# A change to a kernel

A Trainium2 kernel in raw Bass. Each change is traced through the code before it is run; then its result is given, and at the end why.

## The inputs

From the reference program:

~~~python
D_MODEL = 1024
BATCH = 1
SEQ = 512
DEPTH = 1
CHUNK = 64
GMLP_BLOCK = 128
GMLP_GROUPS = 4
GMLP_WIDTH = D_MODEL
GMLP_GROUP_DIM = GMLP_WIDTH // GMLP_GROUPS
SB_HEADS = 16
SB_HEAD_DIM = 64
SB_WIDTH = SB_HEADS * SB_HEAD_DIM
SB_QBLOCK = 128
D_FF = 2816
N_BRANCHES = 2
D_IN = 2 * GMLP_WIDTH + 3 * SB_WIDTH + N_BRANCHES * D_MODEL
EPS = 1e-6
HEAD_DIM = 64
N_SWA_HEADS = 8
N_SWA_KV = 2
WINDOW = 128
BLOCK = 128
N_DSA_HEADS = 4
N_IDX_HEADS = 4
IDX_DIM = 64
TOPK_MAX = 256
N_MEM_HEADS = 4
MEM_LEN = 256
N_BRANCH = 3
D_FF_2 = 4 * D_MODEL
ROPE_THETA = 10000.0
SWA_WIDTH = N_SWA_HEADS * HEAD_DIM
SWA_KV_WIDTH = N_SWA_KV * HEAD_DIM
DSA_WIDTH = N_DSA_HEADS * HEAD_DIM
MEM_WIDTH = N_MEM_HEADS * HEAD_DIM
IN_SPLITS = (SWA_WIDTH, SWA_KV_WIDTH, SWA_KV_WIDTH,
             DSA_WIDTH, HEAD_DIM, HEAD_DIM,
             N_IDX_HEADS * IDX_DIM, IDX_DIM, N_IDX_HEADS,
             MEM_WIDTH, N_BRANCH * D_MODEL)
D_IN_2 = sum(IN_SPLITS)
_drawn_inputs = setup_inputs
def setup_inputs(seed=0):
    out = dict(first_inputs(seed))
    for name, value in second_inputs(seed + 1).items():
        if name != "x":
            out[name + "_2"] = value
    return out
def setup_inputs(seed=0):
    import zlib
    import numpy as np
    out = dict(_drawn_inputs(seed))
    spreads = {}
    factors = {'b_gate': 4.069,
     'gmlp_ln_g': 3.45,
     'gmlp_ln_b': 3.111,
     'g_mix_2': 4.772,
     'b_gate_2': 28.043,
     'sinks_2': 64.0,
     'g_mem_2': 8.0,
     'g_mlp_2': 8.763,
     'g_final_2': 8.246}
    for name, (base, spread) in spreads.items():
        noise = np.random.default_rng([zlib.crc32(name.encode()), seed]).standard_normal(out[name].shape)
        drawn = base * np.exp(spread * noise) if base else spread * noise
        out[name] = __import__('jax').numpy.asarray(drawn.astype(out[name].dtype))
    for name, factor in factors.items():
        out[name] = (out[name] * factor).astype(out[name].dtype)
    return out
~~~

## The kernel

This version passes the check below. Parts that the changes do not touch are left out, as marked.

~~~python
from contextlib import ExitStack
import concourse.bass as bass
from concourse import mybir
from concourse.alu_op_type import AluOpType as ALU
ACT = mybir.ActivationFunctionType
AX = mybir.AxisListType
F32 = mybir.dt.float32
FR = mybir.dt.float32r
I32 = mybir.dt.int32
P = 128
BANK = 512
HD = 64
EPS = 1e-6
SCALE = HD ** -0.5
MASKED = -1e30
OUT_OF_REACH = -1e37
TAKEN = -3e38
ROUND = 1.5 * 2.0 ** 23
TWO_PI = (6.28125, 1.9350051879882812e-03, 3.0199159819567e-07)
PI = 3.1415925
CREDIT = ("pv_done", "wT_copied", "o_copied")
class Tally:
    def __init__(self):
        self.steps, self.i, self.per = dict.fromkeys(CREDIT, 1), None, {}
    def now(self, key, add=0):
        per = self.per.get(key, 0)
        return self.i * per + (self.steps.get(key, 0) + add) if per else self.steps.get(key, 0) + add
    def next(self, key, by=1):
        assert self.i is None or key in self.per, key
        self.steps[key] = self.steps.get(key, 0) + by
        return self.now(key)
    def unit(self):
        u = self.next("unit") - 1
        c, per = self.steps["unit"] - 1, self.per.get("unit", 0)
        assert per % 2 == 0
        landed = self.i * (16 * per) + 32 * (c // 2 + 1) if per else 32 * (c // 2 + 1)
        return u, c % 2, landed
    def loop(self, eng, turns, **per):
        return _Loop(self, eng, turns, per)
class _Loop:
    def __init__(self, tally, eng, turns, per):
        self.t, self.turns, self.per = tally, turns, per
        self.ctx = eng.Fori(0, turns)
    def __enter__(self):
        self.t.i, self.t.per = self.ctx.__enter__(), self.per
        self.before = dict(self.t.steps)
        return self.t.i
    def __exit__(self, *a):
        t = self.t
        if a[0] is None:
            made = {k: n - self.before.get(k, 0) for k, n in t.steps.items()}
            assert {k: n for k, n in made.items() if n} == self.per, (made, self.per)
            for k, n in self.per.items():
                t.steps[k] = self.before.get(k, 0) + n * self.turns
        t.i, t.per = None, {}
        return self.ctx.__exit__(*a)
def build(nc, A, out):
    D, S = A["x"].shape[2], A["x"].shape[1]
    KT, TT = D // P, S // P
    M_LEN = A["mem_2"].shape[1]
    PCOLS = 1732
    V_S, K_D, V_D, Q_I, K_I, W_I, Q_M = 640, 1024, 1088, 1152, 1408, 1472, 1476
    KDUP = PCOLS
    TILE_COLS = [0, 128, 256, 384, 768, 896, Q_I, Q_I + 128, Q_M, Q_M + 128] + [KDUP + P * j for j in range(4)]
    QS, QD, QI, QM, KS, KD, KI = 0, 4, 6, 8, 10, 12, 13
    ROWS = [("ff1_norm", 8), ("mix_norm", 8), ("ff2_norm", 8), ("g_mix_2", 8), ("g_mem_2", 8),
            ("g_mlp_2", 8), ("b_gate", 16), ("b_gate_2", 24)]
    COL = {name: sum(r for _, r in ROWS[:j]) for j, (name, _) in enumerate(ROWS)}
    NCOLS = sum(r for _, r in ROWS)
    HALVES_FF2, HALVES_MLP = 70, 138
    OB = [P * b * (b + 1) // 2 for b in range(TT)]
    ctx = ExitStack()
    with ctx:
        def sb(name, shape, dt=F32):
            return ctx.enter_context(nc.sbuf_tensor(name, shape, dt))
        def sem(name):
            return ctx.enter_context(nc.semaphore(name))
# ... lines 78 to 83 left out
        tmp = sb("tmp", [P, 2, 2, BANK])
# ... lines 85 to 88 left out
        before, after = wsT[:, 0, :], wsT[:, 1, :]
# ... lines 90 to 93 left out
        SS, VAR, REC, ROOT, NEW, R = (stat[:, 4 * j:4 * j + 4] for j in range(6))
# ... lines 95 to 99 left out
        def layout(gap, *tensors):
            with ExitStack() as c:
                if gap:
                    c.enter_context(nc.sbuf_tensor("gap_" + tensors[0][0], [P, gap], F32))
                return [c.enter_context(nc.sbuf_tensor(n, s, d)) for n, s, d in tensors]
# ... lines 105 to 122 left out
        rope_t, trig = layout(4 * T16, ("rope_t", [P, 4, 1280], F32), ("trig", [P, 7, TT * 32], F32))
        logits, pT, vals = layout(
            4 * T16, ("logits", [P, 1024], F32), ("pT", [P, 1024], F32), ("vals", [P, TT, 3 * HD], F32))
        mask, = layout(4 * T16 + 2048 + 3 * TT * HD, ("mask", [P, S], F32))
        oT, = layout(4 * T16 + 4096, ("oT", [P, 8, S], F32))
        o_hi, o_lo = layout(4 * T16, ("o_hi", [P, 8, S], FR), ("o_lo", [P, 8, S], FR))
        gates2, merged2 = layout(0, ("gates2", [P, 24, S], F32), ("merged2", [P, KT, S], F32))
        m2_hi, m2_lo = layout(0, ("m2_hi", [P, KT, S], FR), ("m2_lo", [P, KT, S], FR))
        flat = tmp[:, :, :, :].rearrange("p a b c -> p (a b c)")
        ang, turns, r_sin, r_cos, sin_t, cos_t, misc = (trig[:, j, :] for j in range(7))
        freq, pos_f = misc[:, 0:32], misc[:, 32:36]
        ps = ctx.enter_context(nc.psum_tensor("ps", [P, 8, BANK], F32))
        x_in = sem("x_in")
        const_in = sem("const_in")
        rows_in = sem("rows_in")
        raw_ready = [sem("raw_ready0"), sem("raw_ready1")]
        hi_ready = sem("hi_ready")
        lo_ready = sem("lo_ready")
        weights_used = sem("weights_used")
        half_ready = sem("half_ready")
        half_freed = sem("half_freed")
        prod_ready = sem("prod_ready")
        acthi_ready = sem("acthi_ready")
        operand_ready = sem("operand_ready")
        made = sem("made")
        masks_made = sem("masks_made")
        cols_tr = sem("cols_tr")
        cols_ready = sem("cols_ready")
        sq_ready = sem("sq_ready")
        var_ready = sem("var_ready")
        root_ready = sem("root_ready")
        xn_ready = sem("xn_ready")
        xn_used = sem("xn_used")
        out_ready = sem("out_ready")
        dve_step = sem("dve_step")
        vg_copied = sem("vg_copied")
        ln_ready = sem("ln_ready")
        mix_ready = sem("mix_ready")
        mix_copied = sem("mix_copied")
        pair_ready = sem("pair_ready")
        v_ready = sem("v_ready")
        z_ready = sem("z_ready")
        sig_ready = sem("sig_ready")
        masked_ready = sem("masked_ready")
        w_ready = sem("w_ready")
        wT_ready = sem("wT_ready")
        wT_copied = sem("wT_copied")
        pv_done = sem("pv_done")
        o_copied = sem("o_copied")
        trig_ready = sem("trig_ready")
        sin_ready = sem("sin_ready")
        rope_ready = sem("rope_ready")
        tr_ready = sem("tr_ready")
        tr_copied = sem("tr_copied")
        z_freed = sem("z_freed")
        iscore_ready = sem("iscore_ready")
        causal_ready = sem("causal_ready")
        logit_ready = sem("logit_ready")
        exp_ready = sem("exp_ready")
        prob_ready = sem("prob_ready")
        pT_ready = sem("pT_ready")
        pT_copied = sem("pT_copied")
        o_ready = sem("o_ready")
        stored = sem("stored")
        def kpn(name):
            return A[name][0].rearrange("(k p) n -> p k n", p=P)
        JOBS, CHOICE = [], []
        for b in range(TT):
            last = b == TT - 1
            if not last:
                JOBS += [("index", b + 1, c, P * (b + 2)) for c in range(2)]
                CHOICE += [0, 0]
            JOBS += [("window", b, c, P * min(b + 1, 2)) for c in range(2)]
            JOBS += [("chosen", b, c, P * (b + 1)) for c in range(2)] + [("memory", b, 0, M_LEN)]
            CHOICE += [0] * 5 if last else [3, 3, 3, 3, 4]
        EARLY = [0, 0, 1, 1, 1, 1, 1] + [0, 1, 1, 1, 1, 1, 1] + [0, 1, 1, 1, 1, 1, 1] + [1] * 5
        LATE = [0, 0, 1, 1, 1, 1, 0] + [0, 0, 1, 1, 1, 1, 1] + [0, 0, 1, 0, 1, 1, 1] + [1] * 5
        DONE = [8 + sum(EARLY[:j]) + sum(LATE[:j]) for j in range(len(JOBS) + 1)]
        GROUPS_BETWEEN = 6
        assert DONE[-1] == 8 * GROUPS_BETWEEN and all(8 * g in DONE for g in range(1, GROUPS_BETWEEN))
        def heads_of(kind, c):
            if kind in ("chosen", "index"):
                return [(2 * c + e, BANK * e) for e in range(2)]
            return [(4 * c + g, BANK * (g % 2) + 256 * (g // 2)) for g in range(4)]
        block = ctx.enter_context(nc.Block())
        @block.sync
        def _(sp):
            n = Tally()
            def unit(parts):
                u, slot, _ = n.unit()
                if n.i is not None or u >= 2:
                    sp.wait_ge(lo_ready, u - 1)
                for dst, src in parts(raw[:, slot]):
                    sp.dma_start(dst, src).then_inc(raw_ready[slot], 16)
            def slabs(w, k0, m, c0, width=BANK):
                a = (m + 1) // 2
                unit(lambda r: [(r[:, 0:a, 0:width], w[:, k0:k0 + a, bass.ds(c0, width)]),
                                (r[:, a:m, 0:width], w[:, k0 + a:k0 + m, bass.ds(c0, width)])])
            def gate_up(name, c0):
                gate, up = kpn(name + "_w_gate"), kpn(name + "_w_up")
                for k0 in (0, 4):
                    unit(lambda r: [(r[:, :, 0:256], gate[:, k0:k0 + 4, bass.ds(c0, 256)]),
                                    (r[:, :, 256:512], up[:, k0:k0 + 4, bass.ds(c0, 256)])])
            def groups(name, turns, c0, width=BANK, k0=0, kt=KT):
                w = kpn(name)
                with n.loop(sp, turns, unit=kt // 4) as i:
                    for k in range(k0, k0 + kt, 4):
                        slabs(w, k, 4, i * width + c0, width)
            def ffn(name, first):
                down = kpn(name + "_w_down")
                if first:
                    gate_up(name, 0)
                with n.loop(sp, 8 - first, unit=2) as i:
                    gate_up(name, i * 256 + 256 * first)
                groups(name + "_w_down", 2, 0, kt=16)
                with n.loop(sp, 3, unit=2) as i:
                    gate_up(name, i * 256 + 2048)
                with n.loop(sp, 2, unit=2) as i:
                    for k0 in (16, 19):
                        slabs(down, k0, 3, i * BANK)
            for t in range(TT):
                sp.dma_start(x[:, t, :], A["x"][0, t * P:(t + 1) * P, :]).then_inc(x_in, 16)
            ffn("ff1", 1)
            groups("w_in", 2, 1024)
            groups("w_in", 4, 2048)
            groups("w_in", 2, 4096)
            groups("w_in", 2, 0)
            groups("w_in", 2, 5120)
            groups("w_branch_a", 2, 0)
            groups("w_in", 2, 6144)
            groups("w_branch_b", 2, 0)
            groups("w_out", 2, 0)
            ffn("ff2", 0)
# ... lines 256 to 273 left out
        def _(pool):
# ... lines 275 to 295 left out
            n.next("half_freed", 30 + 28)
            pool.wait_ge(half_freed, n.now("half_freed"))
            pool.memset(before, 1.0).then_inc(made, 1)
            pool.memset(after, 0.0).then_inc(made, 1)
            pool.wait_ge(made, 5)
            pool.affine_select(out=before, in_=before, compare_op=ALU.is_gt, fill=0.0, base=0,
                               pattern=[[-1, P]], channel_multiplier=1).then_inc(made, 1)
            pool.affine_select(out=after, in_=after, compare_op=ALU.is_gt, fill=1.0, base=0,
                               pattern=[[-1, P]], channel_multiplier=1).then_inc(made, 1)
            pool.wait_ge(made, 7)
            def stage_qk(to, tile):
                pool.tensor_copy(to[:, 0, :], qT[:, tile(1), :]).then_inc(pair_ready, 1)
                pool.tensor_copy(to[:, 1, :], kT[:, tile(1), :]).then_inc(pair_ready, 1)
            def stage_v(to, tile):
                pool.wait_ge(pv_done, n.now("pv_done"))
                pool.tensor_copy(to[:, 2, :].rearrange("p (t c) -> p t c", t=TT),
                                 v_tok[:, :, tile(P)]).then_inc(v_ready, 1)
            def diagonals(hh):
                for b in range(TT):
                    pool.wait_ge(sig_ready, n.next("sig_ready"))
                    w = beta[:, hh, OB[b] + P * b:OB[b] + P * b + P]
                    pool.tensor_tensor(w, w, before, ALU.mult).then_inc(masked_ready, 1)
# ... lines 318 to 340 left out
            pool.wait_ge(masks_made, 1)
            pool.affine_select(out=swa_mask, in_=swa_mask, compare_op=ALU.is_ge, fill=MASKED, base=P,
                               pattern=[[-1, 2 * P]], channel_multiplier=1).then_inc(masks_made, 1)
            pool.wait_ge(masks_made, 2)
            pool.affine_select(out=swa_mask, in_=swa_mask, compare_op=ALU.is_gt, fill=MASKED, base=0,
                               pattern=[[1, 2 * P]], channel_multiplier=-1).then_inc(masks_made, 1)
            pool.wait_ge(rope_ready, 1)
            pool.memset(mask[:, 0:P], 0.0).then_inc(masks_made, 1)
            pool.wait_ge(masks_made, 4)
            pool.affine_select(out=mask[:, 0:P], in_=mask[:, 0:P], compare_op=ALU.is_ge, fill=MASKED, base=0,
                               pattern=[[-1, P]], channel_multiplier=1).then_inc(causal_ready, 1)
            for b in range(1, TT):
                pool.wait_ge(iscore_ready, n.next("iscore_ready"))
                diag = flat[:, P * b:P * b + P]
                pool.affine_select(out=diag, in_=diag, compare_op=ALU.is_ge, fill=OUT_OF_REACH, base=0,
                                   pattern=[[-1, P]], channel_multiplier=1).then_inc(causal_ready, 1)
            pool.wait_ge(half_freed, HALVES_MLP)
            pool.dma_start(rows[:], A["g_final_2"].partition_broadcast(P)).then_inc(rows_in, 16)
        @block.tensor
        def _(pe):
            n = Tally()
            def three(out_, w, a, weights_first, first, last):
                (wh, wl), (ah, al) = w, a
                for j, (p, q) in enumerate(((wh, ah), (wh, al), (wl, ah))):
                    lhs, rhs = (p, q) if weights_first else (q, p)
                    mm = pe.matmul(out_, lhs, rhs, start=first and j == 0, stop=last and j == 2)
                return mm
            def group(act, units, weights_first, width=BANK, first_group=False, operands=()):
                k, kt = 0, sum(units)
                for j, m in enumerate(units):
# ... lines 371 to 374 left out
                    for s in range(m):
                        for b in range(4):
                            if k == 0 and b in (0, 2) and not first_group:
                                pe.wait_ge(half_freed, n.now("half_freed", -1 if b == 0 else 0))
                            wc = slice(b * P, (b + 1) * P) if weights_first else slice(0, width)
                            ac = slice(0, S) if weights_first else slice(b * P, (b + 1) * P)
# ... lines 381 to 389 left out
            def groups(turns, act, units, weights_first, width=BANK, new=()):
                operands = fresh(*new)
                with n.loop(pe, turns, unit=len(units), half_freed=2):
                    group(act, units, weights_first, width, operands=operands)
            def fresh(*new):
                before = n.now("operand_ready")
                if new:
                    n.next("operand_ready", new[-1])
                return [before + k for k in new]
            def norm_transposes(tiles):
                for t in range(tiles):
                    pe.wait_ge(xn_ready, n.next("xn_ready"))
                    for k in range(KT):
                        tr = pe.transpose(ps[:, k, t * P:(t + 1) * P],
                                          tmp[:, t % 2, k // 4, (k % 4) * P:(k % 4 + 1) * P], ident[:])
                    tr.then_inc(xn_used, 1)
            h = (h_hi, h_lo)
            hid = (hid_hi, hid_lo)
            def ffn(first):
                norm_transposes(TT)
                if first:
                    group(h, (4, 4), True, first_group=True, operands=fresh(4, 8))
                    groups(7, h, (4, 4), True)
                else:
                    groups(8, h, (4, 4), True, new=(4, 8))
                groups(2, hid, (4, 4, 4, 4), False, new=(2, 4, 6, 8))
                groups(3, h, (4, 4), True)
                groups(2, hid, (3, 3), False, new=(2, 3))
# ... lines 418 to 441 left out
            groups(2, (ya_hi, ya_lo), (4, 4), True, new=(2, 4))
            pe.wait_ge(half_freed, n.now("half_freed"))
            def logits1(c, hh, first=False):
                if hh == 0:
                    pe.wait_ge(pair_ready, n.next("pair_ready", 2))
                half = slice(HD * hh, HD * hh + HD)
                for b in range(TT):
                    if not first:
                        pe.wait_ge(sig_ready, n.next("sig_ready"))
                    pe.matmul(ps[:, 4 + b, 0:P * (b + 1)], pairs[c][half, 0, b * P:(b + 1) * P],
                              pairs[c][half, 1, 0:P * (b + 1)], start=True, stop=True).then_inc(z_ready, 1)
            def transposes1(hh):
                pe.wait_ge(wT_copied, n.now("wT_copied"))
                n.next("wT_copied")
                for b in range(TT):
                    pe.wait_ge(w_ready, n.next("w_ready"))
                    for s in range(b + 1):
                        bank, col = ((0, b), (1, b - 1), (2, b - 2), (2, 2))[s]
                        tr = pe.transpose(ps[:, bank, col * P:(col + 1) * P],
                                          beta[:, hh, OB[b] + s * P:OB[b] + (s + 1) * P], ident[:])
                tr.then_inc(wT_ready, 1)
            def values1(c, hh, behind):
                pe.wait_ge(wT_copied, n.now("wT_copied", -behind))
                if hh == 0:
                    pe.wait_ge(v_ready, n.next("v_ready"))
                    pe.wait_ge(o_copied, n.now("o_copied"))
                    n.next("o_copied")
                for s, at in enumerate((0, 512, 896, 1152)):
# ... lines 470 to 488 left out
            values1(*heads4[3], 0)
            pe.wait_ge(o_copied, n.now("o_copied"))
            groups(2, h, (4, 4), True)
            groups(2, h, (4, 4), True, new=(1, 2))
# ... lines 493 to 496 left out
            for j in range(2):
# ... lines 498 to 500 left out
                for s in range(4):
                    k = 4 * j + s
                    for b in range(4):
                        if k == 0 and b in (0, 2):
                            pe.wait_ge(half_freed, n.now("half_freed", -1 if b == 0 else 0))
                        keys = b < 2
                        wc = slice(b * P, (b + 1) * P) if keys else slice(256, 512)
# ... lines 508 to 518 left out
            def scores(j):
# ... lines 520 to 522 left out
                for g, at in heads_of(kind, c):
                    half = slice(HD * (g % 2), HD * (g % 2) + HD)
                    q0 = {"window": QS, "chosen": QD, "index": QI, "memory": QM}[kind] + g // 2
                    if kind == "window":
                        k = qkT[half, KS + c, (b + 1) * P - nk:(b + 1) * P]
                    elif kind == "memory":
                        k = memT[half, g // 2, :]
                    else:
# ... lines 531 to 534 left out
            def transposes(j):
                kind, b, c, nk = JOBS[j]
                pe.wait_ge(prob_ready, n.next("prob_ready"))
                pe.wait_ge(o_copied, n.now("o_copied"))
                heads = heads_of(kind, c)
                for g, at in heads:
                    for kb in range(nk // P):
                        to = kb * len(heads) * P + (g % len(heads)) * P
                        tr = pe.transpose(ps[:, 6 + to // BANK, to % BANK:to % BANK + P],
                                          logits[:, at + kb * P:at + (kb + 1) * P], ident[:])
                tr.then_inc(pT_ready, 1)
            def values(j):
                kind, b, c, nk = JOBS[j]
                pe.wait_ge(pT_copied, n.next("pT_copied"))
                for g in range(4 if kind == "memory" else 1):
                    for kb in range(nk // P):
                        if kind == "window":
# ... lines 552 to 562 left out
            def slab(at):
# ... lines 564 to 568 left out
                for b in range(4):
                    if k == 0 and b in (0, 2):
                        pe.wait_ge(half_freed, n.now("half_freed", -1 if b == 0 else 0))
                    mm = three(ps[:, b, :], (w_hi[:, slot, k % 4, b * P:(b + 1) * P], w_lo[:, slot, k % 4, b * P:(b + 1) * P]),
                               (h_hi[:, k, :], h_lo[:, k, :]), True, k == 0, k == KT - 1)
# ... lines 574 to 579 left out
            slot = 0
            for at in range(DONE[0]):
                slab(at)
            pe.wait_ge(rope_ready, 1)
# ... lines 584 to 591 left out
            for j, job in enumerate(JOBS):
                if j + 1 < len(JOBS):
                    scores(j + 1)
                for at in range(DONE[j], DONE[j] + EARLY[j]):
                    slab(at)
                if job[0] != "index":
                    transposes(j)
                    for at in range(DONE[j] + EARLY[j], DONE[j + 1]):
                        slab(at)
                    values(j)
# ... lines 602 to 612 left out
        def _(act):
            n = Tally()
            def split(units):
                for j in range(units):
                    _, slot, landed = n.unit()
                    if j:
                        act.wait_ge(weights_used, n.next("weights_used"))
                    elif n.i is not None or n.now("half_ready"):
                        act.wait_ge(half_ready, n.now("half_ready"))
                    act.wait_ge(raw_ready[slot], landed)
                    act.activation(w_hi[:, slot], raw[:, slot], ACT.Copy).then_inc(hi_ready, 1)
            def complete():
                act.wait_ge(half_ready, n.next("half_ready"))
            def passed(halves=2):
                n.next("half_ready", halves)
                n.next("half_freed", halves)
            def dve_groups(turns, units):
                with n.loop(act, turns, unit=units, weights_used=units - 1, half_ready=2, half_freed=2):
                    split(units)
                    passed()
            def copy_groups(turns, dst):
                with n.loop(act, turns, unit=2, weights_used=1, half_ready=2, half_freed=2) as i:
                    split(2)
                    for hf in range(2):
                        complete()
                        to = dst(i, hf)
                        act.activation(to, ps[:, 2 * hf:2 * hf + 2, 0:to.shape[2]], ACT.Copy).then_inc(half_freed, 1)
                        n.next("half_freed")
            def high(dst, src):
                act.wait_ge(prod_ready, n.next("prod_ready"))
                act.activation(dst, src, ACT.Copy).then_inc(acthi_ready, 1)
            def root():
                act.wait_ge(var_ready, n.next("var_ready"))
                act.activation(ROOT, REC, ACT.Sqrt).then_inc(root_ready, 1)
            def squares(src):
                act.activation(stat[:, 96:97], ident[:, 0:1], ACT.Sqrt)
                if n.now("half_freed"):
                    act.wait_ge(half_freed, n.now("half_freed", -1))
                for t in range(2):
                    act.activation(ps[:, 4 + 2 * t:6 + 2 * t, :],
                                   src[:, t, :].rearrange("p (a b) -> p a b", a=2), ACT.Square,
                                   accum_out=SS[:, t:t + 1]).then_inc(sq_ready, 1)
                root()
            def norm(src, tiles, gain):
                squares(src)
                act.wait_ge(xn_used, n.next("xn_used", tiles))
                for k in range(KT):
                    act.activation(h_hi[:, k, 0:tiles * P], ps[:, k, 0:tiles * P], ACT.Copy,
                                   scale=cols[:, gain + k:gain + k + 1]).then_inc(acthi_ready, 1)
            def gate_groups(turns, dst, bias, tile0=0):
                with n.loop(act, turns, unit=2, weights_used=1, half_ready=2, half_freed=2) as i:
                    split(2)
                    for b in range(4):
                        if b % 2 == 0:
                            complete()
                        a = act.activation(dst[:, bass.ds(i * 4 + (b + tile0), 1), :], ps[:, b:b + 1, :], ACT.Sigmoid,
                                           bias=cols[:, bass.ds(i * 4 + (b + bias), 1)])
                        if b % 2:
                            a.then_inc(half_freed, 1)
                            n.next("half_freed")
            def gate_up(i, tile0):
                split(2)
                complete()
                act.activation(tmp[:, 0], ps[:, 0:2, :], ACT.Silu).then_inc(half_freed, 1)
                n.next("half_ready")
                act.wait_ge(half_freed, n.next("half_freed", 2))
                act.activation(hid_hi[:, bass.ds(i * 2 + tile0, 2), :], tmp[:, 1], ACT.Copy).then_inc(acthi_ready, 1)
            def gates_up(turns, tile0):
                with n.loop(act, turns, unit=2, weights_used=1, half_ready=2, half_freed=2) as i:
                    gate_up(i, tile0)
            def ffn(gain, first=0):
                norm(x, TT, gain)
                if first:
                    gate_up(0, 0)
                gates_up(8 - first, 2 * first)
                dve_groups(2, 4)
                gates_up(3, 0)
                dve_groups(2, 2)
# ... lines 691 to 729 left out
            def sigmoids(hh):
                for b in range(TT):
                    nk = P * (b + 1)
                    act.wait_ge(z_ready, n.next("z_ready"))
                    act.activation(beta[:, hh, OB[b]:OB[b] + nk], ps[:, 4 + b, 0:nk], ACT.Sigmoid, scale=SCALE)
                    act.activation(keep[:, hh, OB[b] + b:OB[b] + b + nk], ps[:, 4 + b, 0:nk], ACT.Sigmoid,
                                   scale=-SCALE).then_inc(sig_ready, 1)
            def weights_out():
                act.wait_ge(wT_ready, n.next("wT_ready"))
                act.wait_ge(pv_done, n.now("pv_done"))
                n.next("pv_done")
                act.activation(wT[:, 0:512], ps[:, 0, :], ACT.Copy)
                act.activation(wT[:, 512:1280].rearrange("p (a b) -> p a b", a=2), ps[:, 1:3, 0:384],
                               ACT.Copy).then_inc(wT_copied, 1)
# ... lines 744 to 752 left out
            act.wait_ge(o_copied, 1 + KT)
            for j in range(2):
                act.activation(h_hi[:, 4 * j:4 * j + 4, :], qT[:, 4 * j:4 * j + 4, :], ACT.Copy).then_inc(acthi_ready, 1)
            with n.loop(act, 2, unit=2, weights_used=1, half_ready=2, half_freed=2, prod_ready=2) as i:
                split(2)
                for hf in range(2):
                    passed(1)
                    high(m_hi[:, bass.ds(i * 4 + 2 * hf, 2), :], merged[:, bass.ds(i * 4 + 2 * hf, 2), :])
            dve_groups(2, 2)
            ffn(COL["ff2_norm"])
            squares(x)
            act.wait_ge(rows_in, 48)
            act.wait_ge(out_ready, TT)
            norm(mem_tok, M_LEN // P, COL["g_mem_2"])
            split(2)
            complete()
            act.activation(memT[:], ps[:, 0:2, 0:256], ACT.Copy).then_inc(half_freed, 1)
            complete()
            act.activation(memv[:], ps[:, 2:4, 0:256], ACT.Copy).then_inc(half_freed, 1)
            n.next("half_freed", 2)
            norm(x, TT, COL["g_mix_2"])
            copy_groups(2, lambda i, hf: proj[:, 2 * hf:2 * hf + 2, bass.ds(i * BANK, BANK)])
            copy_groups(2, lambda i, hf: proj[:, 2 * hf:2 * hf + 2, bass.ds(i * 354 + 1024, 354)])
            between = [0, 0]
            def stream(done):
                while between[0] < 2 * GROUPS_BETWEEN and 4 * between[0] <= done:
                    if between[0] and between[0] % 2 == 0:
                        gates_out(between[1])
                        between[1] += 1
                    between[0] += 1
                    _, slot, landed = n.unit()
                    if between[0] % 2 == 0:
                        act.wait_ge(weights_used, n.next("weights_used"))
                    else:
                        act.wait_ge(half_ready, n.now("half_ready"))
                    act.wait_ge(raw_ready[slot], landed)
                    act.activation(w_hi[:, slot], raw[:, slot], ACT.Copy).then_inc(hi_ready, 1)
            def gates_out(i):
                for b in range(4):
                    if b % 2 == 0:
                        complete()
                    c = COL["b_gate_2"] + 4 * i + b
                    a = act.activation(gates2[:, 4 * i + b, :], ps[:, b, :], ACT.Sigmoid, bias=cols[:, c:c + 1])
                    if b % 2:
                        a.then_inc(half_freed, 1)
                        n.next("half_freed")
            stream(0)
            act.wait_ge(trig_ready, 1)
            act.activation(sin_t, r_sin, ACT.Sin)
            act.activation(cos_t, r_cos, ACT.Sin).then_inc(sin_ready, 1)
            stream(4)
            for j in range(len(TILE_COLS)):
                act.wait_ge(tr_ready, j + 1)
                act.activation(qkT[:, j, :], ps[:, 4 + j % 4, :], ACT.Copy).then_inc(tr_copied, 1)
            z0 = n.now("z_ready")
            for j, (kind, b, c, nk) in enumerate(JOBS):
                stream(DONE[j])
                if kind == "index":
                    act.wait_ge(z_ready, z0 + j + 1)
                    act.wait_ge(prob_ready, n.now("prob_ready"))
                    act.activation(flat.rearrange("p (h s) -> p h s", h=4)[:, 2 * c:2 * c + 2, 0:nk],
                                   ps[:, 4:6, 0:nk], ACT.Relu).then_inc(z_freed, 1)
                    continue
                heads = heads_of(kind, c)
                act.wait_ge(logit_ready, n.next("logit_ready"))
                for g, (_, at) in enumerate(sorted(heads, key=lambda x: x[1])):
                    e = act.activation(logits[:, at:at + nk], logits[:, at:at + nk], ACT.Exp,
                                       bias=neg[:, g:g + 1], accum_out=tot[:, g:g + 1])
                if kind == "window":
                    e = act.activation(snk_e[:, 0:4], snk_e[:, 0:4], ACT.Exp)
                e.then_inc(exp_ready, 1)
                n.next("prob_ready")
                act.wait_ge(pT_ready, n.next("pT_ready"))
                w = (nk // P) * len(heads) * P
                act.activation(pT[:, 0:w], ps[:, 6:8, :].rearrange("p a b -> p (a b)")[:, 0:w],
                               ACT.Copy).then_inc(pT_copied, 1)
            gates_out(GROUPS_BETWEEN - 1)
            act.wait_ge(o_copied, 1 + KT + 20)
            for j in range(2):
                act.activation(o_hi[:, 4 * j:4 * j + 4, :], oT[:, 4 * j:4 * j + 4, :], ACT.Copy).then_inc(acthi_ready, 1)
            for c in range(2):
                for kind in range(3):
                    split(1)
                    for hf in range(2):
                        passed(1)
                        if kind == 2:
                            t = slice(4 * c + 2 * hf, 4 * c + 2 * hf + 2)
                            high(m2_hi[:, t, :], merged2[:, t, :])
            dve_groups(2, 2)
            norm(x, TT, COL["g_mlp_2"])
            for c in range(2):
                with n.loop(act, 4, unit=2, weights_used=1, half_ready=2, half_freed=2, prod_ready=2) as i:
                    split(2)
                    for hf in range(2):
                        complete()
                        act.activation(tmp[:, 0], ps[:, 2 * hf:2 * hf + 2, :], ACT.Relu).then_inc(half_freed, 1)
                        n.next("half_freed")
                        high(hid_hi[:, bass.ds(i * 4 + 2 * hf, 2), :], tmp[:, 1])
                if c == 0:
                    dve_groups(2, 4)
                else:
                    split(4)
                    passed()
                    split(3)
                    passed()
            squares(x)
        @block.vector
        def _(dve):
            n = Tally()
            def step(ins):
                ins.then_inc(dve_step, 1)
                dve.wait_ge(dve_step, n.next("dve_step"))
            def split(units):
                for _ in range(units):
                    _, slot, _ = n.unit()
                    dve.wait_ge(hi_ready, n.next("hi_ready"))
                    dve.tensor_tensor(w_lo[:, slot], raw[:, slot], w_hi[:, slot].bitcast(F32),
                                      ALU.subtract).then_inc(lo_ready, 1)
            def complete():
                dve.wait_ge(half_ready, n.next("half_ready"))
            def freed(ins):
                ins.then_inc(half_freed, 1)
                n.next("half_freed")
            def low(dst, src, hi):
                dve.wait_ge(acthi_ready, n.next("acthi_ready"))
                dve.tensor_tensor(dst, src, hi.bitcast(F32), ALU.subtract).then_inc(operand_ready, 1)
                n.next("operand_ready")
            def act_groups(turns):
                with n.loop(dve, turns, unit=2, hi_ready=2, half_ready=2, half_freed=2):
                    split(2)
                    n.next("half_ready", 2)
                    n.next("half_freed", 2)
            def rsqrt(w, src, scale):
                V, C, Q, N_, O = (a[:, 0:w] for a in (VAR, REC, ROOT, NEW, R))
                step(dve.tensor_scalar(V, src, scale, EPS, ALU.mult, ALU.add))
                dve.reciprocal(C, V).then_inc(var_ready, 1)
                dve.wait_ge(root_ready, n.next("root_ready"))
                step(dve.tensor_tensor(N_, Q, Q, ALU.mult))
                step(dve.tensor_tensor(N_, N_, V, ALU.mult))
                step(dve.tensor_scalar(N_, N_, -0.5, 1.5, ALU.mult, ALU.add))
                step(dve.tensor_tensor(O, Q, N_, ALU.mult))
            def squares(src, tiles):
                if tiles > 2 and n.now("half_freed"):
                    dve.wait_ge(half_freed, n.now("half_freed"))
                for t in range(2, tiles):
                    ins = dve.tensor_tensor_reduce(ps[:, 2 * t - 4:2 * t - 2, :].rearrange("p a b -> p (a b)"),
# ... lines 899 to 904 left out
            def norm(src, tiles, gain):
                squares(src, tiles)
                for t in range(tiles):
                    if t >= 2:
                        dve.wait_ge(xn_used, n.now("xn_used", t - 1))
                    dve.tensor_scalar(tmp[:, t % 2].rearrange("p a b -> p (a b)"), src[:, t, :], R[:, t:t + 1],
                                      None, ALU.mult).then_inc(xn_ready, 1)
# ... lines 912 to 919 left out
            def last_norm(rows_at):
                squares(x, TT)
                dve.wait_ge(rows_in, rows_at)
                for t in range(TT):
                    dve.scalar_tensor_tensor(out=x[:, t, :], in0=x[:, t, :], scalar=R[:, t:t + 1], in1=rows[:],
                                             op0=ALU.mult, op1=ALU.mult).then_inc(out_ready, 1)
            def gate_up(turns):
                with n.loop(dve, turns, unit=2, hi_ready=2, half_ready=2, half_freed=2, acthi_ready=1, operand_ready=1) as i:
                    split(2)
                    dve.wait_ge(half_freed, n.next("half_freed"))
                    n.next("half_ready")
                    complete()
                    freed(dve.tensor_tensor(tmp[:, 1], tmp[:, 0], ps[:, 2:4, :], ALU.mult))
                    low(hid_lo[:, bass.ds(i * 2, 2), :], tmp[:, 1], hid_hi[:, bass.ds(i * 2, 2), :])
            def residual(turns, units, scale):
                with n.loop(dve, turns, unit=units, hi_ready=units, half_ready=2, half_freed=2) as i:
                    split(units)
                    add(i, scale)
            def add(i, scale):
                for hf in range(2):
                    complete()
                    to = x[:, 2 * hf:2 * hf + 2, bass.ds(i * BANK, BANK)]
                    freed(dve.scalar_tensor_tensor(out=to, in0=ps[:, 2 * hf:2 * hf + 2, :], scalar=scale, in1=to,
                                                   op0=ALU.mult, op1=ALU.add))
            def ffn(gain):
                norm(x, TT, gain)
                gate_up(8)
                residual(2, 4, 0.5)
                gate_up(3)
                residual(2, 2, 0.5)
# ... lines 950 to 984 left out
            with n.loop(dve, 2, unit=2, hi_ready=2, half_ready=2, half_freed=2, acthi_ready=2, operand_ready=2) as i:
                split(2)
                for hf in range(2):
# ... lines 988 to 990 left out
                    dve.wait_ge(half_freed, n.next("half_freed"))
                    dve.wait_ge(operand_ready, n.now("operand_ready"))
                    dve.tensor_tensor(tmp[:, 1], tmp[:, 0], merged[:, t, :], ALU.mult).then_inc(prod_ready, 1)
                    low(ya_lo[:, t, :], tmp[:, 1], ya_hi[:, t, :])
# ... lines 995 to 1017 left out
            def pair_out(tile):
                dve.wait_ge(pv_done, n.next("pv_done", 2))
                dve.tensor_copy(qT[:, tile, :], ps[:, 3:4, :]).then_inc(o_copied, 1)
# ... lines 1021 to 1056 left out
            for part in TWO_PI:
                step(dve.scalar_tensor_tensor(out=ang, in0=turns, scalar=-part, in1=ang, op0=ALU.mult, op1=ALU.add))
            dve.tensor_scalar(r_sin, ang, PI, -PI, ALU.min, ALU.max)
            step(dve.tensor_scalar(r_cos, ang, 3.141592653589793 / 2, None, ALU.add))
            step(dve.tensor_scalar(turns, r_cos, 3.141592653589793, -2 * 3.141592653589793, ALU.is_gt, ALU.mult))
            step(dve.tensor_tensor(r_cos, r_cos, turns, ALU.add))
            dve.tensor_scalar(r_cos, r_cos, PI, -PI, ALU.min, ALU.max).then_inc(trig_ready, 1)
            act_groups(4)
            between = [0]
            def stream(done):
                while between[0] < 2 * GROUPS_BETWEEN and 4 * between[0] <= done:
                    between[0] += 1
                    split(1)
            stream(0)
            dve.wait_ge(sin_ready, 1)
            dve.wait_ge(half_freed, n.now("half_freed"))
            for c0, heads in ((0, 10), (768, 5), (Q_I, 5)):
                both = proj[:, :, c0:c0 + HD * heads].rearrange("p t (h w) -> p t h w", w=HD)
                x1, x2 = both[:, :, :, 0:32], both[:, :, :, 32:64]
                c, s = (a.rearrange("p (t w) -> p t w", t=TT).unsqueeze(2).broadcast_to([P, TT, heads, 32])
                        for a in (cos_t, sin_t))
                a1, a2, a3, a4 = (rope_t[:, j, 0:TT * heads * 32].rearrange("p (t h w) -> p t h w", t=TT, h=heads)
                                  for j in range(4))
                dve.tensor_tensor(a1, x1, c, ALU.mult)
                dve.tensor_tensor(a2, x2, s, ALU.mult)
                dve.tensor_tensor(a3, x2, c, ALU.mult)
                step(dve.tensor_tensor(a4, x1, s, ALU.mult))
                dve.tensor_tensor(x1, a1, a2, ALU.subtract)
                step(dve.tensor_tensor(x2, a3, a4, ALU.add))
                if c0 == 0:
                    stream(4)
            for j, c0 in enumerate((512, 576, K_D, K_I)):
                for r in range(2):
                    dve.tensor_copy(proj[:, :, KDUP + P * j + HD * r:KDUP + P * j + HD * r + HD], proj[:, :, c0:c0 + HD])
            dve.tensor_copy(vals[:, :, 0:2 * HD], proj[:, :, V_S:V_S + 2 * HD])
            dve.tensor_copy(vals[:, :, 2 * HD:3 * HD], proj[:, :, V_D:V_D + HD])
            dve.tensor_scalar(w_idx, proj[:, :, W_I:W_I + 4], 1.0 / 16, None, ALU.mult).then_inc(rope_ready, 1)
            z0 = 8 * KT
            def outputs(j):
                kind, b, c, nk = JOBS[j]
                dve.wait_ge(o_ready, n.next("o_ready"))
                tiles = 1 if kind == "chosen" else 2
                t0 = {"window": 2 * c, "chosen": 4 + c, "memory": 6}[kind]
                src = ps[0:HD, 6, 0:2 * P * tiles].rearrange("p (a e t) -> p a e t", a=tiles, e=2)
                for e in range(2):
                    ins = dve.tensor_copy(oT[HD * e:HD * e + HD, t0:t0 + tiles, b * P:(b + 1) * P], src[:, :, e, :])
                ins.then_inc(o_copied, 1)
            def choose(b, rounds, last):
                if not rounds:
                    return
                dve.wait_ge(causal_ready, b + 1)
                sc = flat[:, 0:P * (b + 1)]
                for r in range(rounds):
                    step(dve.max(mx8, sc))
                    step(dve.match_replace(sc, mx8, sc, TAKEN))
                if last:
                    step(dve.tensor_scalar(mask[:, 0:P * (b + 1)], sc, 10 * OUT_OF_REACH, MASKED, ALU.is_gt, ALU.mult))
            unread = None
            for j, (kind, b, c, nk) in enumerate(JOBS):
                if kind == "index":
                    stream(DONE[j])
                    if c == 0:
                        continue
                    dve.wait_ge(z_freed, j + 1)
                    sc = flat[:, 0:nk]
                    step(dve.tensor_scalar(sc, sc, w_idx[:, b, 0:1], None, ALU.mult))
                    for g in range(1, 4):
                        ins = dve.scalar_tensor_tensor(out=sc, in0=flat[:, g * BANK:g * BANK + nk],
                                                       scalar=w_idx[:, b, g:g + 1], in1=sc, op0=ALU.mult, op1=ALU.add)
                        if g < 3:
                            step(ins)
                    ins.then_inc(iscore_ready, 1)
                    if unread is not None:
                        outputs(unread)
                        unread = None
                    continue
                heads, row = (2, BANK) if kind == "chosen" else (4, 256)
                lg = logits[:].rearrange("p (h s) -> p h s", s=row)[:, :, 0:nk]
                z = ps[:, 4:6, :].rearrange("p a (c s) -> p (a c) s", s=row)[:, :, 0:nk]
                dve.wait_ge(z_ready, z0 + j + 1)
                dve.wait_ge(pT_ready, n.now("pT_ready"))
                n.next("pT_ready")
                if kind == "memory":
                    ins = dve.tensor_scalar(lg, z, SCALE, None, ALU.mult)
                else:
                    if kind == "chosen" and b == 0:
                        dve.wait_ge(causal_ready, 1)
                    if kind == "window":
                        dve.wait_ge(masks_made, 3)
                    m = swa_mask[:, 256 - nk:256] if kind == "window" else mask[:, 0:nk]
                    ins = dve.scalar_tensor_tensor(out=lg, in0=z, scalar=SCALE,
                                                   in1=m.unsqueeze(1).broadcast_to([P, heads, nk]),
                                                   op0=ALU.mult, op1=ALU.add)
                ins.then_inc(z_freed, 1)
                dve.wait_ge(z_freed, j + 1)
                step(dve.tensor_reduce(mx[:, 0:heads], lg, AX.X, ALU.max))
                if kind == "window":
                    sink = snk[:, 4 * c:4 * c + 4]
                    step(dve.tensor_tensor(mx[:, 0:4], mx[:, 0:4], sink, ALU.max))
                    dve.tensor_tensor(snk_e[:, 0:4], sink, mx[:, 0:4], ALU.subtract)
                dve.tensor_scalar(neg[:, 0:heads], mx[:, 0:heads], -1.0, None, ALU.mult).then_inc(logit_ready, 1)
                stream(DONE[j])
                choose(b + 1, CHOICE[j], kind == "memory")
                if unread is not None:
                    outputs(unread)
                unread = j
                dve.wait_ge(exp_ready, n.next("exp_ready"))
                if kind == "window":
                    step(dve.tensor_tensor(tot[:, 0:4], tot[:, 0:4], snk_e[:, 0:4], ALU.add))
                step(dve.reciprocal(rec[:, 0:heads], tot[:, 0:heads]))
                dve.tensor_tensor(lg, lg, rec[:, 0:heads].unsqueeze(2).broadcast_to([P, heads, nk]),
                                  ALU.mult).then_inc(prob_ready, 1)
            outputs(unread)
            n.next("half_ready", 2 * GROUPS_BETWEEN)
            n.next("half_freed", 2 * GROUPS_BETWEEN)
            for j in range(2):
                t = slice(4 * j, 4 * j + 4)
                low(o_lo[:, t, :], oT[:, t, :], o_hi[:, t, :])
            for c in range(2):
                for kind in range(3):
                    split(1)
                    for hf in range(2):
                        complete()
                        t = slice(4 * c + 2 * hf, 4 * c + 2 * hf + 2)
                        g = slice(8 * kind + 4 * c + 2 * hf, 8 * kind + 4 * c + 2 * hf + 2)
                        banks = ps[:, 2 * hf:2 * hf + 2, :]
                        if kind == 0:
                            freed(dve.tensor_tensor(merged2[:, t, :], gates2[:, g, :], banks, ALU.mult))
                            continue
                        dve.tensor_tensor(tmp[:, 0], gates2[:, g, :], banks, ALU.mult).then_inc(half_freed, 1)
                        dve.wait_ge(half_freed, n.next("half_freed"))
                        ins = dve.tensor_tensor(merged2[:, t, :], merged2[:, t, :], tmp[:, 0], ALU.add)
                        if kind == 1:
                            step(ins)
                        else:
                            ins.then_inc(prod_ready, 1)
                            low(m2_lo[:, t, :], merged2[:, t, :], m2_hi[:, t, :])
            residual(2, 2, 1.0)
            norm(x, TT, COL["g_mlp_2"])
            for c in range(2):
                with n.loop(dve, 4, unit=2, hi_ready=2, half_ready=2, half_freed=2, acthi_ready=2, operand_ready=2) as i:
                    split(2)
                    for hf in range(2):
                        t = bass.ds(i * 4 + 2 * hf, 2)
                        n.next("half_ready")
                        dve.wait_ge(half_freed, n.next("half_freed"))
                        dve.wait_ge(operand_ready, n.now("operand_ready"))
                        dve.tensor_tensor(tmp[:, 1], tmp[:, 0], tmp[:, 0], ALU.mult).then_inc(prod_ready, 1)
                        low(hid_lo[:, t, :], tmp[:, 1], hid_hi[:, t, :])
                if c == 0:
                    residual(2, 4, 1.0)
                else:
                    for i in range(2):
                        split(4 - i)
                        add(i, 1.0)
            last_norm(64)
_INS = ["x", "ff1_norm", "ff1_w_gate", "ff1_w_up", "ff1_w_down", "mix_norm", "w_in", "b_gate",
        "gmlp_ln_g", "gmlp_ln_b", "gmlp_w_s", "gmlp_b_s", "w_branch_a", "w_branch_b", "w_out",
        "ff2_norm", "ff2_w_gate", "ff2_w_up", "ff2_w_down", "final_norm", "mem_2", "positions_2",
        "g_mix_2", "w_in_2", "b_gate_2", "sinks_2", "g_mem_2", "w_mem_kv_2", "w_proj_swa_2",
        "w_proj_dsa_2", "w_proj_mem_2", "w_out_2", "g_mlp_2", "w_mlp_in_2", "w_mlp_out_2", "g_final_2"]
def kernel(**inputs):
    import numpy as np
    import concourse.bacc as bacc
    from concourse.bass_utils import run_bass_kernel_spmd
    nc = bacc.Bacc("TRN2", target_bir_lowering=False, num_devices=1)
    arrays, aps = {}, {}
    def give(name, a):
        arrays[f"in_{name}"] = a
        aps[name] = nc.dram_tensor(f"in_{name}", a.shape, mybir.dt.from_np(a.dtype), kind="ExternalInput").ap()
# ... lines 1227 to 1231 left out
    out = nc.dram_tensor("out_0", shape, F32, kind="ExternalOutput").ap()
# ... lines 1233 to 1236 left out
~~~

## The check

Each version is built for the chip and then run in the instruction-level simulator with its race detector on. The run must end, and the outputs must be finite and agree with the reference within bounds. A version can fail by a data race, a semaphore race, a deadlock, NaN or inf, wrong values, a read of memory that it has not written, or a refusal by the build. The simulator fills memory that was never written with NaN and refuses most reads of bytes that still belong to an earlier tile. The race detector takes semaphore waits and drains, with what follows from them, as order. Queue order serves between TensorE's matmuls and transposes, except in the row-tile case below; on another engine it does not order a compute instruction's write after an earlier compute instruction's read, whatever the distance. It also counts as data races, when nothing orders them, two engines on one PSUM bank and 32-partition quadrant, reads included; two matmuls from different row tiles of one tiling mode into one bank and quadrant; and two Pool instructions in which different Q7 cores both read or both write the same 16 partitions, the cores being counted from each operand's start partition. A wait on an engine's compute instruction covers its earlier compute instructions. Most reads of SBUF or PSUM bytes last written under another tensor's name are refused, padding included.

## Change 1, to the kernel above

~~~diff
--- before.py
+++ after.py
@@ -176,6 +176,7 @@
         tr_copied = sem("tr_copied")
         z_freed = sem("z_freed")
         iscore_ready = sem("iscore_ready")
+        choice_made = sem("choice_made")
         causal_ready = sem("causal_ready")
         logit_ready = sem("logit_ready")
         exp_ready = sem("exp_ready")
@@ -195,8 +196,8 @@
             JOBS += [("window", b, c, P * min(b + 1, 2)) for c in range(2)]
             JOBS += [("chosen", b, c, P * (b + 1)) for c in range(2)] + [("memory", b, 0, M_LEN)]
             CHOICE += [0] * 5 if last else [3, 3, 3, 3, 4]
-        EARLY = [0, 0, 1, 1, 1, 1, 1] + [0, 1, 1, 1, 1, 1, 1] + [0, 1, 1, 1, 1, 1, 1] + [1] * 5
-        LATE = [0, 0, 1, 1, 1, 1, 0] + [0, 0, 1, 1, 1, 1, 1] + [0, 0, 1, 0, 1, 1, 1] + [1] * 5
+        EARLY = [0, 0, 1, 1, 1, 1, 0] + [0, 1, 1, 1, 1, 1, 0] + [0, 1, 1, 1, 0, 1, 1] + [1, 0, 1, 1, 1]
+        LATE = [0, 0, 1, 1, 1, 1, 1] + [0, 0, 1, 1, 1, 1, 2] + [0, 0, 1, 0, 2, 1, 1] + [1, 2, 1, 1, 1]
         DONE = [8 + sum(EARLY[:j]) + sum(LATE[:j]) for j in range(len(JOBS) + 1)]
         GROUPS_BETWEEN = 6
         assert DONE[-1] == 8 * GROUPS_BETWEEN and all(8 * g in DONE for g in range(1, GROUPS_BETWEEN))
@@ -806,10 +807,11 @@
                 act.activation(qkT[:, j, :], ps[:, 4 + j % 4, :], ACT.Copy).then_inc(tr_copied, 1)
             z0 = n.now("z_ready")
             for j, (kind, b, c, nk) in enumerate(JOBS):
-                stream(DONE[j])
                 if kind == "index":
+                    stream(DONE[j])
                     act.wait_ge(z_ready, z0 + j + 1)
-                    act.wait_ge(prob_ready, n.now("prob_ready"))
+                    if b > 1:
+                        act.wait_ge(choice_made, b - 1)
                     act.activation(flat.rearrange("p (h s) -> p h s", h=4)[:, 2 * c:2 * c + 2, 0:nk],
                                    ps[:, 4:6, 0:nk], ACT.Relu).then_inc(z_freed, 1)
                     continue
@@ -821,6 +823,7 @@
                 if kind == "window":
                     e = act.activation(snk_e[:, 0:4], snk_e[:, 0:4], ACT.Exp)
                 e.then_inc(exp_ready, 1)
+                stream(DONE[j])
                 n.next("prob_ready")
                 act.wait_ge(pT_ready, n.next("pT_ready"))
                 w = (nk // P) * len(heads) * P
@@ -1110,7 +1113,9 @@
                     step(dve.max(mx8, sc))
                     step(dve.match_replace(sc, mx8, sc, TAKEN))
                 if last:
-                    step(dve.tensor_scalar(mask[:, 0:P * (b + 1)], sc, 10 * OUT_OF_REACH, MASKED, ALU.is_gt, ALU.mult))
+                    dve.tensor_scalar(mask[:, 0:P * (b + 1)], sc, 10 * OUT_OF_REACH, MASKED,
+                                      ALU.is_gt, ALU.mult).then_inc(choice_made, 1)
+                    dve.wait_ge(choice_made, b)
             unread = None
             for j, (kind, b, c, nk) in enumerate(JOBS):
                 if kind == "index":
@@ -1155,8 +1160,6 @@
                     step(dve.tensor_tensor(mx[:, 0:4], mx[:, 0:4], sink, ALU.max))
                     dve.tensor_tensor(snk_e[:, 0:4], sink, mx[:, 0:4], ALU.subtract)
                 dve.tensor_scalar(neg[:, 0:heads], mx[:, 0:heads], -1.0, None, ALU.mult).then_inc(logit_ready, 1)
-                stream(DONE[j])
-                choose(b + 1, CHOICE[j], kind == "memory")
                 if unread is not None:
                     outputs(unread)
                 unread = j
@@ -1166,6 +1169,8 @@
                 step(dve.reciprocal(rec[:, 0:heads], tot[:, 0:heads]))
                 dve.tensor_tensor(lg, lg, rec[:, 0:heads].unsqueeze(2).broadcast_to([P, heads, nk]),
                                   ALU.mult).then_inc(prob_ready, 1)
+                stream(DONE[j])
+                choose(b + 1, CHOICE[j], kind == "memory")
             outputs(unread)
             n.next("half_ready", 2 * GROUPS_BETWEEN)
             n.next("half_freed", 2 * GROUPS_BETWEEN)
~~~

### Trace

1. The hunks in order.
 - `choice_made = sem("choice_made")`: one new semaphore.
 - `EARLY`, `LATE`: which TensorE slabs stand before `transposes(j)` and which after; `DONE` is derived from both.
 - ScalarE job loop: `stream(DONE[j])` stays first for index jobs. The wait on `prob_ready` becomes `choice_made >= b - 1` for b > 1. It guards the Relu into `flat` (the bytes of `tmp`).
 - ScalarE non-index jobs: `stream(DONE[j])` moves behind `e.then_inc(exp_ready, 1)`, before the `pT_ready` wait. It touches `w_hi`, `raw`, PSUM banks 0-3, `gates2` and `half_freed`.
 - VectorE `choose`: the `mask` write raises `choice_made` in place of `dve_step`, then waits for `b`.
 - VectorE job loop: `stream` and `choose` move from before `outputs(unread)` to after the `prob_ready` instruction.

2. Schedule counts. JOBS has 7+7+7+5 = 26 entries. The sums EARLY+LATE per job are:
 - block 0: 0,0,2,2,2,2,1 = 9
 - block 1: 0,1,2,2,2,2,2 = 11
 - block 2: 0,1,2,1,2,2,2 = 10
 - block 3: 2,2,2,2,2 = 10

 DONE runs 8,8,8,10,12,14,16 | 17,17,18,20,22,24,26 | 28,28,29,31,32,34,36 | 38,40,42,44,46, then 48. The old lists give the same sums job by job. The assert needs 48 at the end and 8, 16, 24, 32, 40 inside, and all are there.

3. Which `stream` call makes each unit? `4 * between[0] <= done` makes unit u at the first call with done >= 4u. Unit 2 comes at job 0, unit 3 at job 4 (DONE 12), 4 at job 6, 5 at job 10, 6 at job 12, 7 at job 14, 8 at job 18, 9 at job 20, 10 at job 22 and 11 at job 24. Slabs 8, 12, 16, 20, 24, 28, 32, 36, 40 and 44 fall at jobs 2, 4, 6, 10, 12, 15, 18, 20, 22 and 24. No slab needs a unit made in a later job, and no job crosses a multiple of 4 after its own DONE.

4. Can an early slab block TensorE in the job whose `stream` now comes late? Take job 12: DONE 24, EARLY 1. TensorE issues `scores(13)`, then slab 24, which needs unit 6 and the halves freed by `gates_out(2)`. ScalarE reaches that stream after exp(12). Exp(12) needs `logit_ready` of job 12, and that needs z of job 12, issued by TensorE during job 11. VectorE also calls `outputs(11)` first, and `values(11)` precedes slab 24. `gates_out(2)` waits for slab 23, issued in job 11. VectorE reaches its split after prob(12), which needs only exp(12). Nothing there needs `transposes(12)`, so the chain closes. Jobs 4, 10, 20 and 24 have the same form.

5. The late case, job 6 (DONE 16, 0 early, 1 late). TensorE does `scores(7)`, then `transposes(6)` on `prob_ready`. Slab 16 waits for `gates_out(1)` and unit 4, then comes `values(6)`. ScalarE: exp, stream(16) with `gates_out(1)` on slab 15 from job 5, `pT_ready`, pT copy. VectorE: prob, split on `hi_ready`, choose. Slab 16 waits on work that precedes the pT copy, and `values(6)` on the copy itself. No cycle. Jobs 18 (slab 32) and 22 (slab 40) repeat it. The slab body is partly left out, but each unit's predecessors are issued before job j, so a `weights_used` wait for them can be met.

6. `choice_made` values. `choose(b + 1, CHOICE[j], kind == "memory")` has rounds 4 and last true at jobs 6, 13 and 20, with inner b = 1, 2, 3. The increments give 1, 2, 3 and the waits ask for 1, 2, 3. At job 25 rounds is 0 and the function returns before either. ScalarE waits for 1 at jobs 7 and 8 (b=2) and for 2 at jobs 14 and 15 (b=3). Only VectorE increments, each time after its previous wait, so every threshold is met by one definite increment.

7. Does the new wait protect `flat`? Relu at job 7 overwrites heads 0 and 1 of `flat`, while `max`, `match_replace` and the mask operation read `sc`, its first row. The mask operation carries the increment and comes after all of them. VectorE's head-sum reads come earlier still. Pool's diagonal select is ordered through `causal_ready`, which `choose` waits for. Relu at job 8 writes heads 2 and 3 under the same wait. At jobs 0 and 1, `prob_ready` stood at 0 formerly, so dropping it removes no order.

8. Could that wait deadlock? TensorE's `scores(8)` may need `z_freed` from relu(7), which needs `choice_made` 1 from VectorE at the end of job 6. VectorE there needs `hi_ready` of unit 4, made by ScalarE before it leaves job 6. `choose` needs `causal_ready` >= 2, from Pool after the index sum at job 1. No link goes to job 8. VectorE's `outputs(6)` stands at job 8 behind relu(8); `transposes(9)` waits for it, later than all of these.

9. The removed `prob_ready` wait also ordered ScalarE behind VectorE's `z_freed` increment of the memory job. `z_freed` is raised by two engines. ScalarE's job 6 waits `logit_ready`, which VectorE raises after its `z_freed` increment and the wait on it. The increments of jobs 6 and 7 therefore stay ordered. VectorE's next increment, at job 9, follows its wait for relu(8).

10. `mask` hazards. The last reads, in the chosen jobs, carry `z_freed` and are followed by `dve.wait_ge(z_freed, j + 1)`, before the write at job 6, 13 or 20. The next reads come after `dve.wait_ge(choice_made, b)`. The Trainium skill's VectorE page says the pipeline drain does not make same-engine read-after-write safe; this semaphore wait replaces the one inside `step`. `mx8` and `sc` keep `step` each round. At job 2 the first `choose` reads Pool's result through `causal_ready`.

11. The prob multiply has no direct VectorE wait. Its neighbours are now the split (`w_lo`, `raw`, `w_hi`) and `choose` (`flat`, `mx8`, `mask`), neither of which overwrites `lg` or `rec`. The next write of `logits` waits for `pT_ready`, hence for the transposes that waited for `prob_ready`. `rec` is rewritten after that too.

12. Moved split and `outputs`. `w_hi[slot]` is still overwritten only after `half_ready` or `weights_used`, and `w_lo` after `hi_ready`, which follows them. `gates_out` keeps its counter order in banks 0-3, with `complete()` before reads. `outputs` keeps its `o_ready` wait before bank 6 and now runs without `choose` ahead of it. `transposes(j)` still waits `o_copied`.

13. Operands are unchanged in form: the mask operation is SBUF to SBUF with the same shape. One more semaphore leaves the named ones below the 256 on the core, of which some are reserved. The rounds still total 3+3+3+3+4 = 16 per block, all before the block that uses the mask, so the selection is the same.

14. Weighing: every cycle tried opened, and every overwrite tested has a wait. The riskiest new access is the Relu overwrite of `flat` at jobs 7 and 14 without the `prob_ready` wait; `act.wait_ge(choice_made, b - 1)` against the increment on the mask operation closes it. The remaining doubt is in the unprinted parts of `slab` and `scores`. The forecast is that the version passes.

Verdict before the run: it passes the check (chance of passing: 92 in 100).

### Result

The version passed the check.

## Why change 1 passed

A near version failed with a data race:

~~~text
RaceCondition: Single-core race (core 0)
READ(tmp) without proper synchronization with prior op WRITE(tmp) which is Activation instruction #514, but this READ is only synchronized with Activation instructions through #512.
Prior Instruction I-7770 : ACT Activation wait:S[prob_ready]>=5 out=[dt.float32@tmp_set:[[2048, 128], [512, 2], [1, 384]]] in=[dt.float32@ps_set+2048:[[4096, 128], [512, 2], [1, 384]], 0, 1, 0] func=ActivationFunctionType.Relu  update:S[z_freed]++1
Current Instruction I-9504 : DVE Max wait:S[causal_ready]>=2 out=[dt.float32@stat_set+48:[[100, 128], [1, 8]]] in=[dt.float32@tmp_set:[[2048, 128], [1, 256]]]  update:S[dve_step]++1
~~~

From that version to this one:

~~~diff
--- before.py
+++ after.py
@@ -177,4 +177,5 @@
         z_freed = sem("z_freed")
         iscore_ready = sem("iscore_ready")
+        choice_made = sem("choice_made")
         causal_ready = sem("causal_ready")
         logit_ready = sem("logit_ready")
@@ -810,5 +811,6 @@
                     stream(DONE[j])
                     act.wait_ge(z_ready, z0 + j + 1)
-                    act.wait_ge(prob_ready, n.now("prob_ready"))
+                    if b > 1:
+                        act.wait_ge(choice_made, b - 1)
                     act.activation(flat.rearrange("p (h s) -> p h s", h=4)[:, 2 * c:2 * c + 2, 0:nk],
                                    ps[:, 4:6, 0:nk], ACT.Relu).then_inc(z_freed, 1)
@@ -1112,5 +1114,7 @@
                     step(dve.match_replace(sc, mx8, sc, TAKEN))
                 if last:
-                    step(dve.tensor_scalar(mask[:, 0:P * (b + 1)], sc, 10 * OUT_OF_REACH, MASKED, ALU.is_gt, ALU.mult))
+                    dve.tensor_scalar(mask[:, 0:P * (b + 1)], sc, 10 * OUT_OF_REACH, MASKED,
+                                      ALU.is_gt, ALU.mult).then_inc(choice_made, 1)
+                    dve.wait_ge(choice_made, b)
             unread = None
             for j, (kind, b, c, nk) in enumerate(JOBS):
~~~

The place most likely to break is ScalarE's Relu into `flat`, which shares `tmp`'s bytes. `choose` now runs after the multiply that raises `prob_ready`, so that semaphore no longer says the top-k has finished with `flat`.

The near version kept `act.wait_ge(prob_ready, n.now("prob_ready"))`. Its message shows the gap. The Relu has `S[prob_ready]>=5`, the count of jobs 2 to 6, and writes rows 384 wide from the start of `tmp` (heads 0 and 1), so it is job 7. The Max reads 256 columns after `causal_ready` 2 and is likely the first of job 6's four rounds. Nothing orders that read with the Relu.

In this version the Relu waits `act.wait_ge(choice_made, b - 1)`. The increment sits on the mask operation, the last reader of `sc` in the block. The values agree: 1, 2 and 3 are made at jobs 6, 13 and 20, and ScalarE asks for 1 at jobs 7 and 8 and for 2 at 14 and 15. In the original kernel `choose` stood before the multiply, so `prob_ready` covered it.

The deciding rule is the check's: only waits and drains order engines. The Trainium skill agrees that engines run in parallel and meet only through semaphores. On a chip the overwrite could spoil the selection; not run there.

The moved `stream` calls close too: each gate group waits on slabs issued in earlier jobs.

The trace in hindsight. The forecast was right. Steps 6 and 7 decided it: they matched the `choice_made` counts to the Relu waits and named the mask operation as the last reader of `flat`. Step 14 picked the same access that the near version's race hits. The `DONE` list, the unit jobs and the slab jobs of steps 2 and 3 recount correctly. Step 5 leaned on the partly printed `slab` for its waits, and step 8 on the partly printed `scores` ("may need"); the pass settles in the simulator that neither hangs.

To carry over. When a reader of a shared buffer is moved behind the semaphore increment that used to cover it, look for waits on other engines that relied on that increment. Check that the new one sits on the last reader and that its counts match at each block.
